# A change to a kernel

A Trainium2 kernel in raw Bass. Each change is traced through the code before it is run; then its result is given, and at the end why.

## The inputs

From the reference program:

~~~python
D_MODEL = 1024
BATCH = 1
SEQ = 512
DEPTH = 2
GRID_W = 64
CTX_LEN = 256
HEAD_DIM = 64
NA_HEADS = 4
NA_ROWS = 8
NA_COLS = 16
MLA_HEADS = 4
MLA_Q_LORA = 256
MLA_KV_LORA = 192
MLA_NOPE = 64
MLA_ROPE = 32
MLA_V = 64
SG_GROUPS = 4
SG_CHUNK = 128
SG_WIDTH = 256
GQA_HEADS = 4
GQA_KV_HEADS = 2
N_BRANCH = 4
BRANCH_WIDTH = 256
FFN_DIM = 2816
CONV_WIDTH = 3
Q_BLOCK = 128
ROPE_THETA = 10000.0
EPS = 1e-6
NEG_INF = -1e30
NA_IN = 3 * NA_HEADS * HEAD_DIM
MLA_IN = MLA_Q_LORA + MLA_KV_LORA + MLA_ROPE
SG_IN = 2 * SG_WIDTH
GQA_IN = (GQA_HEADS + 2 * GQA_KV_HEADS) * HEAD_DIM
IN_WIDTH = NA_IN + MLA_IN + SG_IN + GQA_IN
kernel_name = "hybrid_natten_mla_gmlp_gqa_diffusion_block"
~~~

The reference program's inputs, by name, type and shape:

~~~text
x: float32 [1, 512, 1024]
c: float32 [1, 1024]
ctx: float32 [1, 256, 1024]
c_ctx: float32 [1024]
w_ada: float32 [2, 1024, 6144]
b_ada: float32 [2, 6144]
w_in: float32 [2, 1024, 2272]
na_q_norm: float32 [2, 64]
na_k_norm: float32 [2, 64]
na_rpb: float32 [2, 4, 15, 31]
mla_cq_norm: float32 [2, 256]
mla_ckv_norm: float32 [2, 192]
mla_w_uq: float32 [2, 256, 384]
mla_w_ukv: float32 [2, 192, 512]
mla_q_norm: float32 [2, 96]
mla_k_norm: float32 [2, 96]
sg_v_norm: float32 [2, 256]
sg_w_s: float32 [2, 4, 128, 128]
sg_b_s: float32 [2, 4, 128]
gqa_q_norm: float32 [2, 64]
gqa_k_norm: float32 [2, 64]
w_branch: float32 [2, 4, 256, 1024]
w_gate: float32 [2, 4, 1024, 1024]
b_gate: float32 [2, 4, 1024]
w_out: float32 [2, 1024, 1024]
w_up: float32 [2, 1024, 5632]
conv_w: float32 [2, 3, 5632]
conv_b: float32 [2, 5632]
w_down: float32 [2, 2816, 1024]
~~~

## The kernel

This version passes the check below. Parts that the changes do not touch are left out, as marked.

~~~python
from contextlib import ExitStack
import concourse.bass as bass
from concourse import mybir
F32 = mybir.dt.float32
F32R = mybir.dt.float32r
ALU = mybir.AluOpType
ACT = mybir.ActivationFunctionType
AX = mybir.AxisListType
P = 128
D = 1024
KT = D // P
SEQ, CTX = 512, 256
T = SEQ + CTX
DEPTH = 2
GRID_W = 64
HD = 64
NHEAD = 4
# ... lines 18 to 21 left out
MLA_K = 96
# ... lines 23 to 30 left out
ADA_T = 6 * KT
ADA_1 = 2 * KT
C_NAQ, C_NAK, C_GQ, C_GK, C_MQ, C_MK, C_CQ, C_CKV, C_MK2, C_BG = 0, 1, 2, 3, 4, 5, 6, 8, 10, 11
C_W0, C_W1, C_W2, C_CB = (C_BG + NBR * KT + 2 * FFN_T * i for i in range(4))
N_PAR = C_CB + 2 * FFN_T
M_ONE, M_256, M_192, M_64, M_MLA, M_ID = range(6)
SH1, SC1, G1, SH2, SC2, G2 = (KT * i for i in range(6))
PH_ADA, PH_NORM1, PH_MLA, PH_NA, PH_GS, PH_SG, PH_MERGE, PH_OUT, PH_NORM2, PH_FFN = 0, 1, 2, 4, 6, 8, 9, 10, 11, 12
PHASES = PH_FFN + 2 * len(GROUPS)
ROT_MLA = [(i // 16) * 16 + (i + 8) % 16 for i in range(32)]
ROT_GQA = [(i + 16) % 32 for i in range(32)]
SIGNALS = """
w_hi w_lo block_done sub_gemm phase_pe phase_act phase_dve
ada_used scale_acc mod_step silu_c cc_loaded par_loaded const_loaded sg_loaded bias_loaded mask_loaded mask_step
# ... lines 45 to 51 stand in the diff
class Base:
    def __init__(self):
        self.v = {}
    def __getitem__(self, name):
        return self.v.get(name, 0)
    def advance(self, **counts):
        for name, n in counts.items():
            self.v[name] = self.v.get(name, 0) + n
def width(l):
    return T if l < DEPTH - 1 else SEQ
def mod_tiles(l):
# ... lines 63 to 81 stand in the diff
        self.z = len(src) if z is None else z
def items(kind, l):
    w = width(l)
    if kind == "mla":
        return ([Item("ckv", [(0, 0, P, M_192), (1, 0, HD, M_192)], (0, P), T, C_CKV),
                 Item("kr", [(1, 64, 96, M_MLA)], (64, 96), T, C_MK, rope=2),
                 Item("cq", [(2, 0, P, M_256), (3, 0, P, M_256)], (0, P), w, C_CQ)]
                + [Item("mk", [(4 + h, 0, P, M_64)], (0, P), T, C_MK2, 2 * h, z=2) for h in range(NHEAD // 2)]
                + [Item("mq", [(6 + h, 0, P, M_MLA)], (0, P), w, C_MQ, h, rope=2) for h in range(NHEAD)])
    if kind == "na":
        return ([Item("nq", [(t, 0, P, M_64)], (0, P), w, C_NAQ, t, z=len(segs(w))) for t in range(2)]
                + [Item("nk", [(2 + t, 0, P, M_64)], (0, P), T, C_NAK, t, z=2) for t in range(2)])
# ... lines 94 to 106 left out
def block_of(kind, t):
    if kind == "mla" and t >= 4:
        return (5, False) if t < 6 else (4, t == 9)
    return t, True
def in_counts(kind, l):
    its = items(kind, l)
    n_rope = sum(i.rope is not None for i in its)
    return dict(sq=sum(len(i.src) for i in its), ss=len(its), y0=len(its), y_sq=len(its), newton=2 * len(its),
                in_zn=sum(i.z for i in its), in_hi=4 * (kind == "mla"), in_lo=4 * (kind == "mla"),
# ... lines 116 to 125 stand in the diff
                    gate_add=(NBR - 1) * KT, y_hi=KT, y_lo=KT)
def up_counts(w, n):
    return dict(up_lin=2 * n, up_tap=(2 * len(segs(w)) - 1) * 2 * n, up_conv=2 * n, up_act=n, up_mul=n, up_hi=n,
                up_lo=n)
def hybrid_backbone_kernel(nc, x_in, cc_in, cb_in, w_ada, w_mod, w_all, par, sg_gain, sg_ws, sg_bs, bias_na, mask_na,
# ... lines 131 to 133 left out
    with es:
        def sb(name, shape, dt=F32):
            return es.enter_context(nc.sbuf_tensor(name, shape, dt))
        def sem(name):
            return es.enter_context(nc.semaphore(name))
        XY = sb("XY", [P, KT * T])
        H_hi, H_lo = sb("H_hi", [P, KT, T], F32R), sb("H_lo", [P, KT, T], F32R)
        F_hi, F_lo = sb("F_hi", [P, KT, T], F32R), sb("F_lo", [P, KT, T], F32R)
# ... lines 142 to 144 left out
        TM = sb("TM", [P, 5, T])
        PAR, MOD = sb("PAR", [P, N_PAR]), sb("MOD", [P, 2, ADA_T + ADA_1])
        CC, ADAB = sb("CC", [P, KT, 2]), sb("ADAB", [P, DEPTH * ADA_T])
        SGG, SGW, SGB = sb("SGG", [P, 256]), sb("SGW", [P, NHEAD, P]), sb("SGB", [P, 2, P])
        MT = sb("MT", [P, 6, P])
        ROPE = sb("ROPE", [P, 4, SEQ])
        SM = sb("SM", [P, 64])
        PS = es.enter_context(nc.psum_tensor("PS", [P, 4096], F32))
# ... lines 153 to 160 stand in the diff
        TT = TM[:, 4, :]
        def ra(at, a, b):
            return RA[:, at:at + a * b].rearrange("p (a b) -> p a b", a=a)
        MQ, MK, MV = ra(0, 4, T), ra(3072, 4, T), ra(6144, 6, 256)
        NQ, NK, NV = ra(0, 2, T), ra(1536, 2, T), ra(3072, 6, 256)
        GQ, GK, GV = ra(0, 2, T), ra(1536, 1, T), ra(2304, 6, P)
        SV, SU = ra(3072, 6, 256), ra(4608, 2, T)
        BR, SIG = ra(0, NBR, T), ra(3072, 2, T)
        UA, UG = ra(0, 2, T), ra(1536, 2, T)
# ... lines 170 to 175 left out
        BANKS = PS[:, 0:6 * 512].rearrange("p (b n) -> p b n", b=6)
        def pair(i, w=T):
            return PS[:, 1024 * i:1024 * i + w]
        def bank(i):
            return PS[:, 512 * i:512 * i + 512]
        def colmajor(ap):
            return ap.rearrange("p (c r) -> p r c", c=GRID_W)
        def rowmajor(ap):
            return ap.rearrange("p (r c) -> p r c", c=GRID_W)
        EPSB = SM[:, 63:64]
        def hcm(f, k):
# ... lines 187 to 207 stand in the diff
                return TT
            if it.to == "kr":
                return MK[r0:r1, 0, :]
            return {"mq": MQ, "nq": NQ, "nk": NK, "gq": GQ, "gk": GK}[it.to][r0:r1, it.idx, :]
        def rope_operands(it):
            r0, r1 = (64, 96) if it.to in ("mq", "kr") else it.rows
            d = MQ[r0:r1, it.idx, :] if it.to == "mq" else dest(it)
            return d[:, 0:SEQ], TT[r0:r1, 0:SEQ]
        S = {n: sem(n) for n in SIGNALS}
# ... lines 217 to 222 left out
        def wait(eng, name, value):
            if not isinstance(value, int) or value > 0:
                eng.wait_ge(S[name], value)
        def first(i):
            return isinstance(i, int) and i == 0
        def begin(eng, n, *others):
            for o in others:
                wait(eng, "phase_" + o, n)
# ... lines 231 to 240 left out
        def _(sp):
# ... lines 242 to 267 left out
        def _(pool):
            done_rope = [0]
            def rotate(kind, l):
                tt = nc.gpsimd.tensor_tensor
                for it in items(kind, l):
# ... lines 273 to 278 left out
                    r0, r1 = (64, 96) if it.rope else it.rows
# ... lines 280 to 298 left out
            pool.dma_start(MT[:, :, :], mats_in).then_inc(S["const_loaded"], 16)
            pool.dma_start(ROPE[:, :, :], rope_in).then_inc(S["const_loaded"], 16)
            for l in range(DEPTH):
                p0 = PHASES * l
                if l:
                    begin(pool, p0, "pe", "act", "dve")
                    pool.dma_start(PAR[:, :], par[l]).then_inc(S["par_loaded"], 16)
                    pool.dma_start(x_spill, XY[:, :]).then_inc(S["x_spilled"], 16)
# ... lines 307 to 312 left out
                pool.dma_start(TAB, bias_na[l]).then_inc(S["bias_loaded"], 16)
# ... lines 314 to 325 left out
                pool.wait_ge(S["y_lo"], KT * (l + 1) - 1)
                pool.dma_start(X3[:, 0:KT - 1, 0:w], x3[:, 0:KT - 1, 0:w]).then_inc(S["x_head"], 16)
                begin(pool, p0 + PH_MERGE + 1, "act", "dve")
                pool.dma_start(X3[:, KT - 1, 0:w], x3[:, KT - 1, 0:w]).then_inc(S["x_reloaded"], 16)
        @block.tensor
        def _(pe):
            base = Base()
            done = [0]
            def mm(o, lhsT, rhs, start, stop):
                return nc.tensor.matmul(o, lhsT, rhs, start=start, stop=stop)
            def have_block(b):
                pe.wait_ge(S["w_hi"], b + 1)
                pe.wait_ge(S["w_lo"], b + 1)
            def gemm(pi, w, slot, terms):
                n = len(terms)
                for k, (c, r, m, hi, lo) in enumerate(terms):
                    for q, (x, y) in enumerate(((W_hi, hi), (W_hi, lo), (W_lo, hi))):
                        for s0, sn in segs(w):
                            ins = mm(pair(pi)[0:m, s0:s0 + sn], x[0:r, slot, c:c + m], y[0:r, s0:s0 + sn],
                                     k == 0 and q == 0, k == n - 1 and q == 2)
                return ins
            def gemm_k(pi, w, slot, k, n, hi, lo):
                for q, (x, y) in enumerate(((W_hi, hi), (W_hi, lo), (W_lo, hi))):
                    for s0, sn in segs(w):
                        ins = mm(pair(pi)[:, s0:s0 + sn], x[:, slot, P * k:P * k + P], y[:, k, s0:s0 + sn],
                                 k == 0 and q == 0, k == n - 1 and q == 2)
                return ins
            def two_early_tiles(widths, b):
                n_hi, n_lo = base["norm_hi"] - KT, base["norm_lo"] - KT
                for k in range(KT):
                    for t in range(2):
# ... lines 357 to 361 left out
                        ins = gemm_k(t, widths[t], (b + t) % 2, k, KT, H_hi, H_lo)
                        if k == KT - 1:
                            ins.then_inc(S["block_done"], 1)
# ... lines 365 to 367 left out
            def ada_tile(o, w):
                for k in range(KT):
                    ins = mm(o, w[:, P * k:P * k + P], CC[:, k, :], k == 0, k == KT - 1)
# ... lines 371 to 376 left out
            def norm(ph, w, own_squares=False):
                if not own_squares:
                    begin(pe, ph, "act", "dve")
                    pe.wait_ge(S["sq_sum"], base["sq_sum"] + KT - 1)
                    for s0, sn in segs(w):
                        ins = mm(pair(3)[:, s0:s0 + sn], MT[:, M_ONE, :], TT[:, s0:s0 + sn], True, True)
# ... lines 383 to 386 left out
                for k in range(KT):
                    pe.wait_ge(S["sq"], base["sq"] + k + 1)
                    for s0, sn in segs(w):
                        ins = mm(pair(3)[:, s0:s0 + sn], MT[:, M_ONE, :], SQ[k % 2][:, s0:s0 + sn],
# ... lines 391 to 393 left out
            def statistic(its, i):
# ... lines 395 to 398 left out
                o0, o1 = it.rows
                for s0, sn in segs(it.w):
                    for q, (_, r0, r1, mat) in enumerate(it.src):
                        ins = mm(pair(3)[o0:o1, s0:s0 + sn], MT[r0:r1, mat, o0:o1],
                                 SQ[(c + q) % 2][r0:r1, s0:s0 + sn], q == 0, q == len(it.src) - 1)
                ins.then_inc(S["ss"], 1)
            def in_phase(kind, l, ph):
# ... lines 406 to 438 left out
                if kind == "mla":
                    first, n_blocks, kg, nv, x_hi, x_lo = 5, 1, 2, 256, F_hi, F_lo
                elif kind == "na":
                    first, n_blocks, kg, nv, x_hi, x_lo = 4, 2, 4, 256, H_hi, H_lo
                else:
                    first, n_blocks, kg, nv, x_hi, x_lo = 3, 4, 2, 384, H_hi, H_lo
                for g in range(n_blocks):
                    b = b0 + first + g
                    have_block(b)
                    for tb in order:
                        if g == 0 and tb % 2 == 0:
                            i = max(n for n, x in enumerate(its) if any(s[0] == p_last[tb // 2] for s in x.src))
                            pe.wait_ge(S["in_zn"], base["in_zn"] + sum(x.z for x in its[:i + 1]))
                        for kk in range(kg):
# ... lines 453 to 464 left out
                            ins = mm(bank(tb)[:, 0:nv], th, wl, False, last)
                    ins.then_inc(S["block_done"], 1)
                done[0] = b0 + first + n_blocks
                if kind == "gs":
                    pe.wait_ge(S["tok_copy"], base["tok_copy"] + 2)
                    for t in range(2):
                        b = done[0]
                        have_block(b)
                        gemm(t, width(l), b % 2, H_TERMS).then_inc(S["block_done"], 1)
                        done[0] += 1
                base.advance(**in_counts(kind, l))
# ... lines 476 to 523 stand in the diff
                n_ch = width(l) // P
                pe.wait_ge(S["sg_vn"], base["sg_vn"] + n_ch)
                for g in range(2):
                    for n in range(n_ch):
                        for e in range(2):
                            gg = 2 * g + e
                            ins = mm(pair(g)[HD * e:HD * e + HD, P * n:P * n + P], SV[:, n, HD * gg:HD * gg + HD],
                                     SGW[:, gg, :], True, True)
                    ins.then_inc(S["sg_mix"], 1)
                base.advance(sg_vn=n_ch, sg_mix=2)
            def merge(l, ph):
                begin(pe, ph, "act", "dve")
                w, b0 = width(l), done[0]
                def body(i, _):
                    for u in range(2):
                        b = b0 + (NBR + 1) * u
                        have_block(i * 10 + b)
                        for r in range(NBR):
                            wait(pe, "br_copy", i * 8 + (base["br_copy"] + NBR * u + r - 1))
                            gemm(2 + r % 2, w, b % 2, f_terms([256 * r, 256 * r + P], 2 * r)).then_inc(
                                S["sub_gemm" if r < NBR - 1 else "block_done"], 1)
                        for r in range(NBR):
                            b += 1
                            have_block(i * 10 + b)
                            wait(pe, "gate_sig", i * 8 + (base["gate_sig"] + NBR * u + r - 1))
# ... lines 549 to 552 left out
            def out_tiles(ph, w, k_tiles, free, made, pair_read, n_read):
# ... lines 554 to 556 left out
                for k in range(k_tiles):
                    pe.wait_ge(S[made], base[made] - k_tiles + k + 1)
                    ins = gemm_k(0, w, b0 % 2, k, k_tiles, F_hi, F_lo)
# ... lines 560 to 616 left out
        def _(act):
            base = Base()
            done = [0]
            def op(o, i, func, **kw):
                return nc.scalar.activation(o, i, func, **kw)
# ... lines 622 to 628 left out
            def norm(ph, w, sc, sh, own_squares=False):
# ... lines 630 to 644 left out
                for k in range(KT):
# ... lines 646 to 649 left out
                    for c, (s0, sn) in enumerate(segs(w)):
                        ins = op(v[:, s0:s0 + sn], SQ[k % 2][:, s0:s0 + sn], ACT.Identity,
                                 scale=MOD[:, c, sc + k:sc + k + 1], bias=MOD[:, c, sh + k:sh + k + 1])
# ... lines 653 to 656 left out
            def in_phase(kind, l, ph):
# ... lines 658 to 661 left out
                for what, t in events(kind):
# ... lines 663 to 685 left out
                    r0, r1 = it.rows
                    act.wait_ge(S["ss"], base["ss"] + t + 1)
                    y, r = Y0[t % 2][r0:r1, 0:it.w], RT[t % 2][r0:r1, 0:it.w]
                    wait(act, "newton", base["newton"] + 2 * (t - 1) if t >= 2 else 0)
# ... lines 690 to 692 left out
                    if t >= 2:
                        act.wait_ge(S["in_zn"], base["in_zn"] + sum(x.z for x in its[:t - 1]))
                    op(r, y, ACT.Square).then_inc(S["y_sq"], 1)
                    if it.to in ("cq", "ckv"):
                        for q, (_, s0, s1, _) in enumerate(it.src):
                            n_hi += 1
                            act.wait_ge(S["in_zn"], base["in_zn"] + sum(x.z for x in its[:t]) + q + 1)
                            op(F_hi[s0:s1, 3 + n_hi, 0:it.w], TT[s0:s1, 0:it.w], ACT.Copy).then_inc(S["in_hi"], 1)
                if kind == "mla":
                    act.wait_ge(S["rope_step"], base["rope_step"] + 3)
                    for h in range(1, NHEAD):
                        op(MK[64:96, h, :], MK[64:96, 0, :], ACT.Copy).then_inc(S["kr_copy"], 1)
                first, n_blocks = {"mla": (5, 1), "na": (4, 2), "gs": (3, 4)}[kind]
                for g in range(n_blocks):
                    used(0, 0, b0 + first + g)
                done[0] = b0 + first + n_blocks
                if kind == "gs":
                    op(GV[:, :, :], BANKS[:, :, 0:P], ACT.Copy).then_inc(S["tok_copy"], 1)
                    op(SV[:, :, :], BANKS[:, :, P:P + 256], ACT.Gelu_apprx_tanh).then_inc(S["tok_copy"], 1)
                    for t in range(2):
                        used(0, 0, done[0])
                        op(SU[:, t, 0:width(l)], pair(t, width(l)), ACT.Gelu_apprx_tanh).then_inc(S["sg_u"], 1)
                        done[0] += 1
                else:
                    op((MV if kind == "mla" else NV)[:, :, :], BANKS[:, :, 0:256], ACT.Copy).then_inc(S["tok_copy"], 1)
# ... lines 718 to 751 stand in the diff
                n_ch = width(l) // P
                for n in range(n_ch):
                    op(TM[:, n // 3, 256 * (n % 3):256 * (n % 3) + 256], SV[:, n, :], ACT.Square, accum_out=SM[:, n:n + 1]).then_inc(S["sg_sq"], 1)
                act.wait_ge(S["sg_sq"], base["sg_sq"] + n_ch)
                op(SM[:, 8:8 + n_ch], SM[:, 0:n_ch], ACT.Abs_reciprocal_sqrt, scale=1.0 / 256, bias=EPSB
                   ).then_inc(S["sg_y0"], 1)
                w = width(l)
                for g in range(2):
                    act.wait_ge(S["sg_o"], base["sg_o"] + g + 1)
                    op(F_hi[:, 4 + g, 0:w], TM[:, 2 + g, 0:w], ACT.Copy).then_inc(S["sg_hi"], 1)
                base.advance(sg_sq=n_ch, sg_y0=1, sg_o=2, sg_hi=2)
            def merge(l, ph):
# ... lines 764 to 769 left out
                def split_y(k):
                    act.wait_ge(S["gate_add"], base["gate_add"] + 3 * (k + 1))
                    op(F_hi[:, k, 0:w], X3[:, k, 0:w], ACT.Copy).then_inc(S["y_hi"], 1)
                def body(i, last):
                    for u in range(2):
                        b = b0 + (NBR + 1) * u
                        for r in range(NBR):
# ... lines 777 to 780 left out
                            wait(act, "gate_mul", i * 8 + (base["gate_mul"] + NBR * (u - 1) + r + 1)
                                 if not first(i) or u else 0)
                            op(BR[:, r, 0:w], pair(2 + r % 2, w), ACT.Copy).then_inc(S["br_copy"], 1)
                        if first(i) and u == 0 and l < DEPTH - 1:
                            silu_c(1)
                        for r in range(NBR):
# ... lines 787 to 790 left out
                            op(SIG[:, r % 2, 0:w], pair(r % 2, w), ACT.Sigmoid,
                               bias=PAR[:, bass.ds(i * 2 + (u + C_BG + KT * r), 1)]).then_inc(S["gate_sig"], 1)
# ... lines 793 to 813 left out
            def ffn(l, ph):
                w = width(l)
                for g, n in enumerate(GROUPS):
                    begin(act, ph + 2 * g, "pe", "dve")
                    b0, t0 = done[0], sum(GROUPS[:g])
                    def body(i, _):
                        for u in range(4):
# ... lines 821 to 824 left out
                            op((UA, UG)[gate][:, s, 0:w], pair(u, w), ACT.Identity,
                               scale=PAR[:, bass.ds(i * 2 + (C_W1 + col), 1)],
                               bias=PAR[:, bass.ds(i * 2 + (C_CB + col), 1)]).then_inc(S["up_lin"], 1)
# ... lines 828 to 867 left out
        def _(dve):
            base = Base()
            done = [0]
            def tt(o, a, b, f):
                return nc.vector.tensor_tensor(o, a, b, f)
            def stt(o, a, s, b, f0, f1):
                return nc.vector.scalar_tensor_tensor(o, a, s, b, f0, f1)
            def sub(o, a, hi):
                return tt(o, a, hi.bitcast(F32), ALU.subtract)
            def split_lo(slot, n_hi):
                dve.wait_ge(S["w_hi"], n_hi)
                sub(W_lo[:, slot, :], W_st[:, slot, :], W_hi[:, slot, :]).then_inc(S["w_lo"], 1)
# ... lines 880 to 883 left out
            def newton(r0, r1, w, n, ss):
# ... lines 885 to 888 left out
                stt(t, m, EPS, t, ALU.add, ALU.mult).then_inc(S["newton"], 1)
                dve.wait_ge(S["newton"], b + 1)
                stt(t, t, -3.0, y, ALU.add, ALU.mult).then_inc(S["newton"], 1)
                dve.wait_ge(S["newton"], b + 2)
            n_mod = [0]
            def one_plus_scale(c):
                m = MOD[:, :, c:c + KT]
                nc.vector.tensor_scalar(m, m, 1.0, -0.5, ALU.add, ALU.mult).then_inc(S["mod_step"], 1)
                n_mod[0] += 1
# ... lines 898 to 906 stand in the diff
                    dve.wait_ge(scale_loaded[j % 2], 16 * (j // 2 + 1))
                    for c in range(2):
                        if j == 0:
                            dve.wait_ge(S["cb_silu"], c + 1)
                        wait(dve, "scale_acc", 2 * j + c)
                        nc.vector.tensor_tensor_reduce(SCALE_P, SCALE_W[j % 2], CB[c], 1.0, 0.0, ALU.mult, ALU.add,
# ... lines 913 to 916 left out
                v = PS[:, 0:2 * KT].rearrange("p (j c) -> p c j", c=2)
                for c in range(2):
                    m = MOD[:, c, SC1:SC1 + KT]
                    tt(m, m, ADAB[:, SC1:SC1 + KT], ALU.add).then_inc(S["mod_step"], 1)
                    tt(MOD[:, c, SH1:SH1 + KT], v[:, c, :], ADAB[:, SH1:SH1 + KT], ALU.add
                       ).then_inc(S["mod_step"], 1)
                n_mod[0] += 4
                dve.wait_ge(S["mod_step"], n_mod[0])
            def norm(ph, w, own_squares=False):
                begin(dve, ph, "pe", "act")
                newton(0, P, w, 0, base["ss"] + (KT if own_squares else 1))
                def lo(k):
                    dve.wait_ge(S["norm_hi"], base["norm_hi"] + k + 1)
                    sub(H_lo[:, k, 0:w], (Y0[0], TT)[k % 2][:, 0:w], H_hi[:, k, 0:w]).then_inc(S["norm_lo"], 1)
                for k in range(KT):
                    wait(dve, "norm_v", base["norm_v"] + k - 1 if k >= 2 else 0)
                    tt(SQ[k % 2][:, 0:w], X3[:, k, 0:w], RT[0][:, 0:w], ALU.mult).then_inc(S["norm_u"], 1)
# ... lines 934 to 937 left out
            def in_phase(kind, l, ph):
# ... lines 939 to 941 left out
                for what, t in events(kind):
# ... lines 943 to 955 left out
                    r0, r1 = it.rows
                    rt = RT[t % 2]
                    newton(r0, r1, it.w, t, base["ss"] + t + 1)
                    for q, (tile, s0, s1, _) in enumerate(it.src):
# ... lines 960 to 971 left out
                        elif kind == "na":
                            stt(colmajor(d[:, 0:SEQ]), rowmajor(src[r0:r1, 0:SEQ]), gain, rowmajor(rt[r0:r1, 0:SEQ]),
                                ALU.mult, ALU.mult).then_inc(S["in_zn"], 1)
# ... lines 975 to 978 left out
                        elif it.to == "mk":
                            for h in range(2):
                                e0, e1 = HD * h, HD * (h + 1)
                                stt(MK[0:HD, it.idx + h, :], src[e0:e1, 0:T], PAR[e0:e1, it.gain:it.gain + 1],
                                    rt[e0:e1, 0:T], ALU.mult, ALU.mult).then_inc(S["in_zn"], 1)
# ... lines 984 to 988 left out
                    if it.rope is not None:
                        dve.wait_ge(S["in_zn"], base["in_zn"] + z)
                        dl, s = rope_operands(it)
                        wait(dve, "in_lo", base["in_lo"] + n_lo)
                        wait(dve, "rope_step", base["rope_step"] + 3 * n_rope)
                        nc.vector.stream_shuffle(s, dl, ROT_MLA if it.rope else ROT_GQA).then_inc(S["rope_shuf"], 1)
                        n_rope += 1
                if kind == "mla":
                    dve.wait_ge(S["bias_loaded"], 16 * (l + 1))
                    dve.wait_ge(S["mask_loaded"], 16 * (l + 1))
                    for h in range(NHEAD):
                        tt(TAB[:, h, :], TAB[:, h, :], MASK, ALU.add).then_inc(S["mask_step"], 1)
                    dve.wait_ge(S["mask_step"], NHEAD * (l + 1))
                first, n_blocks = {"mla": (5, 1), "na": (4, 2), "gs": (3, 6)}[kind]
                for g in range(n_blocks):
                    used(0, 0, b0 + first + g)
                done[0] = b0 + first + n_blocks
# ... lines 1006 to 1052 stand in the diff
                w, n_ch = width(l), width(l) // P
                c = [base["sg_step"]]
                ms, y, t = SM[:, 0:n_ch], SM[:, 8:8 + n_ch], SM[:, 16:16 + n_ch]
                def step(ins):
                    ins.then_inc(S["sg_step"], 1)
                    c[0] += 1
# ... lines 1059 to 1061 left out
                step(nc.vector.tensor_scalar(ms, ms, 1.0 / 256, EPS, ALU.mult, ALU.add))
                step(tt(t, ms, y, ALU.mult))
# ... lines 1064 to 1068 left out
                for g in range(2):
# ... lines 1070 to 1073 left out
                    tt(o, o, SU[:, g, 0:w], ALU.mult).then_inc(S["sg_o"], 1)
                for g in range(2):
                    dve.wait_ge(S["sg_hi"], base["sg_hi"] + g + 1)
                    sub(F_lo[:, 4 + g, 0:w], TM[:, 2 + g, 0:w], F_hi[:, 4 + g, 0:w]).then_inc(S["sg_lo"], 1)
# ... lines 1078 to 1132 left out
            def out_tiles(w, gate, name, last_phase=False, squares=False, reloads=0):
                b0 = done[0]
                def body(i, final):
                    for u in range(2):
# ... lines 1137 to 1139 left out
                        for c, (s0, sn) in enumerate(segs(w)):
                            x = XY[:, bass.ds(i * (2 * T) + (u * T + s0), sn)]
                            ins = stt(x, pair(u)[:, s0:s0 + sn], MOD[:, c, bass.ds(i * 2 + (gate + u), 1)], x,
# ... lines 1143 to 1250 left out
    blocks, pars, sgg, sgw, sgb, bias = [], [], [], [], [], []
# ... lines 1252 to 1293 left out
        ft = lambda v: v.reshape(-1, P).T
# ... lines 1295 to 1319 left out
    for e, (first, dim, rows) in enumerate(((0, HD, P), (64, 32, 96))):
# ... lines 1321 to 1340 left out
~~~

## The check

Each version is built for the chip and then run in the instruction-level simulator with its race detector on. The run must end, and the outputs must be finite and agree with the reference within bounds. A version can fail by a data race, a semaphore race, a deadlock, NaN or inf, wrong values, a read of memory that it has not written, or a refusal by the build. The simulator fills memory that was never written with NaN and refuses most reads of bytes that still belong to an earlier tile.

## Change 1, to the kernel above

~~~diff
--- before.py
+++ after.py
@@ -45,7 +45,7 @@
 adab_loaded cb_silu mod_acc mod_fold x_loaded sq_sum x_head x_reloaded x_spilled out_stored
 sq ss y0 newton norm_u norm_v norm_hi norm_lo
 y_sq in_zn in_hi in_lo h_perm rope_shuf rope_step kr_copy tok_done tok_copy
-scores s_tab s_max s_nm s_exp s_rinv s_norm s_tr s_pt s_pv s_hi s_lo
+scores s_tab s_max s_exp s_rinv s_norm s_tr s_pt s_pv s_hi s_lo
 sg_u sg_sq sg_y0 sg_step sg_vn sg_mix sg_add sg_o sg_hi sg_lo
 br_copy gate_sig gate_mul gate_add y_hi y_lo out_add
 up_lin up_tap up_conv up_act up_mul up_hi up_lo down_add""".split()
@@ -63,19 +63,33 @@
     return (ADA_T, 2) if l < DEPTH - 1 else (ADA_T - ADA_1, 1)
 def segs(w):
     return [(0, SEQ), (SEQ, CTX)] if w == T else [(0, SEQ)]
-def tasks(kind, l):
+class Unit:
+    def __init__(self, pair, heads, q0, keys, table):
+        self.pair, self.heads, self.q0, self.keys, self.table = pair, heads, q0, keys, table
+        self.n = sum(n for _, n in keys)
+        self.groups = [(a, min(a + 4, 2 * self.n // P)) for a in range(0, 2 * self.n // P, 4)]
+    def column(self, c):
+        for k0, n in self.keys:
+            if c < n:
+                return k0 + c, n - c
+            c -= n
+def units(kind, l):
     out = []
-    for h in range(NHEAD):
+    for p, heads in enumerate(((0, 3), (1, 2)) if kind == "gs" else ((0, 1), (2, 3))):
         for j in range(SEQ // P):
             if kind == "na":
                 k0, n, tc = NA_WIN[j]
-                out.append((h, j * P, [(k0, n), (SEQ, CTX)], tc))
+                out.append(Unit(p, heads, j * P, [(SEQ, CTX), (k0, n)], tc))
             else:
-                out.append((h, j * P, [(0, SEQ), (SEQ, CTX)], None))
+                out.append(Unit(p, heads, j * P, [(0, T)], None))
         if width(l) == T:
             for j in range(CTX // P):
-                out.append((h, SEQ + j * P, [(SEQ, CTX)], None))
+                out.append(Unit(p, heads, SEQ + j * P, [(SEQ, CTX)], None))
     return out
+def stores(kind):
+    return 2 if kind == "gs" else 1
+def groups_before(us, u):
+    return sum(len(x.groups) for x in us[:u])
 class Item:
     def __init__(self, to, src, rows, w, gain, idx=0, rope=None, z=None):
         self.to, self.src, self.rows, self.w, self.gain, self.idx, self.rope = to, src, rows, w, gain, idx, rope
@@ -116,10 +130,10 @@
                 rope_shuf=n_rope, rope_step=3 * n_rope, kr_copy=3 * (kind == "mla"),
                 sub_gemm=5 * (kind == "mla"), h_perm=2 * KT * (kind == "na"), tok_copy=2 if kind == "gs" else 1, sg_u=2 * (kind == "gs"))
 def att_counts(kind, l):
-    ts = tasks(kind, l)
-    n = len(ts)
-    return dict(scores=n, s_max=n, s_nm=n, s_exp=n, s_rinv=n, s_norm=n, s_tr=n, s_pt=n, s_pv=n, s_hi=n, s_lo=n,
-                s_tab=sum(t[3] is not None for t in ts))
+    us = units(kind, l)
+    n, g = len(us), groups_before(us, len(us))
+    return dict(scores=n, s_max=n, s_exp=2 * n, s_rinv=2 * n, s_norm=2 * n, s_tr=g, s_pt=g, s_pv=n,
+                s_hi=stores(kind) * n, s_lo=stores(kind) * n, s_tab=2 * sum(x.table is not None for x in us))
 def norm_counts(own_squares):
     return dict(sq=KT, ss=KT if own_squares else 1, y0=1, y_sq=1, newton=2, norm_u=KT, norm_v=KT, norm_hi=KT, norm_lo=KT)
 MERGE_COUNTS = dict(sub_gemm=3 * KT, br_copy=NBR * KT, gate_sig=NBR * KT, gate_mul=NBR * KT,
@@ -153,8 +167,9 @@
         X3 = XY[:, :].rearrange("p (k t) -> p k t", k=KT)
         TAB = XY[:, 0:NHEAD * NAW].rearrange("p (h n) -> p h n", h=NHEAD)
         MASK = XY[:, NHEAD * NAW:(NHEAD + 1) * NAW]
-        PB = [XY[:, 3584 + T * i:3584 + T * (i + 1)] for i in range(2)]
-        PT = [XY[:, 5120:5120 + T], TM[:, 0, :]]
+        TMA = TM[:, :, :].rearrange("p a t -> p (a t)")
+        PB = [[XY[:, 3584 + T * i:3584 + T * (i + 1)] for i in range(2)], [XY[:, 5120:5120 + T], TM[:, 4, :]]]
+        PT = [TMA[:, 2 * T * i:2 * T * (i + 1)] for i in range(2)]
         SQ = [TM[:, 0, :], TM[:, 1, :]]
         Y0 = [TM[:, 2, :], XY[:, 4480:4480 + T]]
         RT = [TM[:, 3, :], XY[:, 4480 + T:4480 + 2 * T]]
@@ -187,21 +202,29 @@
             if k < 6:
                 return f[:, 4:8, :].rearrange("p a t -> p (a t)")[:, SEQ * k:SEQ * (k + 1)]
             return f[:, 0:2, :].rearrange("p a t -> p (a t)")[:, SEQ * (k - 6):SEQ * (k - 5)]
-        def f_store(f, ft, o0, q0, kind):
+        def f_store(f, ft, r0, r1, q0, kind):
             if kind == "na" and q0 < SEQ:
-                return f[o0:o0 + HD, ft, 0:SEQ].rearrange("p (r c) -> p c r", c=GRID_W)[:, q0 // 8:q0 // 8 + 16, :]
-            return f[o0:o0 + HD, ft, q0:q0 + P]
-        def ps_out(j, o0, q0, kind):
-            o = bank(6 + j % 2)[o0:o0 + HD, 0:P]
+                return f[r0:r1, ft, 0:SEQ].rearrange("p (r c) -> p c r", c=GRID_W)[:, q0 // 8:q0 // 8 + 16, :]
+            return f[r0:r1, ft, q0:q0 + P]
+        def score_set(u, n):
+            return PS[:, 1536 * (u % 2):1536 * (u % 2) + 2 * T].rearrange("p (h t) -> p h t", h=2)[:, :, 0:n]
+        def f_pairs(f, unit, kind):
+            if kind == "gs":
+                spots = [(HD * (h % 2), HD * (h % 2) + HD, 6 + h // 2) for h in unit.heads]
+            else:
+                spots = [(0, P, (2 if kind == "mla" else 0) + unit.pair)]
+            return [(f_store(f, ft, r0, r1, unit.q0, kind), ps_out(r0, r1, unit.q0, kind)) for r0, r1, ft in spots]
+        def ps_out(r0, r1, q0, kind):
+            o = bank(7)[r0:r1, 0:P]
             return o.rearrange("p (c r) -> p c r", r=8) if kind == "na" and q0 < SEQ else o
         def operands(kind, h):
             if kind == "mla":
-                return MQ[0:MLA_K, h, :], MK[0:MLA_K, h, :], MV, HD * h, HD * (h % 2), 2 + h // 2
+                return MQ[0:MLA_K, h, :], MK[0:MLA_K, h, :], MV, HD * h
             r = HD * (h % 2)
             if kind == "na":
-                return NQ[r:r + HD, h // 2, :], NK[r:r + HD, h // 2, :], NV, HD * h, r, h // 2
+                return NQ[r:r + HD, h // 2, :], NK[r:r + HD, h // 2, :], NV, HD * h
             g = HD * (h // 2)
-            return GQ[g:g + HD, h % 2, :], GK[g:g + HD, 0, :], GV, g, r, 6 + h // 2
+            return GQ[g:g + HD, h % 2, :], GK[g:g + HD, 0, :], GV, g
         def dest(it):
             r0, r1 = it.rows
             if it.to in ("cq", "ckv"):
@@ -476,48 +499,58 @@
             def attention(kind, l, ph):
                 begin(pe, ph, "act", "dve")
                 wait(pe, "rope_step", base["rope_step"])
-                ts = tasks(kind, l)
-                def scores(j):
-                    h, q0, keys, _ = ts[j]
-                    wait(pe, "s_exp", base["s_exp"] + j - 1 if j >= 2 else 0)
-                    q, k, *_ = operands(kind, h)
-                    c = 0
-                    for k0, n in keys:
-                        a = 0
-                        while a < n:
-                            m = min(n - a, 512 - (c + a) % 512)
-                            ins = mm(pair(j % 2)[:, c + a:c + a + m], q[:, q0:q0 + P], k[:, k0 + a:k0 + a + m],
-                                     True, True)
-                            a += m
-                        c += n
+                us = units(kind, l)
+                def chunk(u, i, c, n):
+                    q, k, *_ = operands(kind, us[u].heads[i])
+                    q0, k0 = us[u].q0, us[u].column(c)[0]
+                    a = 1536 * (u % 2) + T * i + c
+                    return mm(PS[:, a:a + n], q[:, q0:q0 + P], k[:, k0:k0 + n], True, True)
+                def scores(u):
+                    wait(pe, "s_exp", base["s_exp"] + 2 * (u - 1) if u >= 2 else 0)
+                    n = us[u].n
+                    if kind == "mla":
+                        for i in range(2):
+                            for c, m in ((0, 512), (512, 256)) if i == 0 else ((0, 256), (256, 512)):
+                                if c < n:
+                                    ins = chunk(u, i, c, min(m, n - c))
+                    else:
+                        for c in range(0, n, 256):
+                            for i in range(2):
+                                ins = chunk(u, i, c, min(256, n - c))
                     ins.then_inc(S["scores"], 1)
-                def transposes(j):
-                    pe.wait_ge(S["s_norm"], base["s_norm"] + j + 1)
-                    wait(pe, "s_pt", base["s_pt"] + j)
-                    for t in range(sum(n for _, n in ts[j][2]) // P):
-                        ins = nc.tensor.transpose(pair(2)[:, P * t:P * t + P], PB[j % 2][:, P * t:P * t + P],
-                                                  MT[:, M_ID, :])
+                def transposes(u, g):
+                    first, stop = us[u].groups[g]
+                    nk = us[u].n // P
+                    pe.wait_ge(S["s_norm"], base["s_norm"] + 2 * u + (2 if stop > nk else 1))
+                    wait(pe, "s_pt", base["s_pt"] + groups_before(us, u) + g)
+                    for t in range(first, stop):
+                        p = PB[u % 2][t // nk]
+                        ins = nc.tensor.transpose(bank(6)[:, P * (t - first):P * (t - first) + P],
+                                                  p[:, P * (t % nk):P * (t % nk) + P], MT[:, M_ID, :])
                     ins.then_inc(S["s_tr"], 1)
-                def values(j):
-                    h, q0, keys, _ = ts[j]
-                    pe.wait_ge(S["s_pt"], base["s_pt"] + j + 1)
-                    wait(pe, "s_lo", base["s_lo"] + j - 1 if j >= 2 else 0)
-                    _, _, v, c, o0, _ = operands(kind, h)
-                    kts = [(k0 + a) // P for k0, n in keys for a in range(0, n, P)]
-                    for t, kt in enumerate(kts):
-                        ins = mm(bank(6 + j % 2)[o0:o0 + HD, 0:P], v[:, kt, c:c + HD], PT[j % 2][:, P * t:P * t + P],
-                                 t == 0, t == len(kts) - 1)
+                def values(u):
+                    pe.wait_ge(S["s_pt"], base["s_pt"] + groups_before(us, u + 1))
+                    wait(pe, "s_lo", base["s_lo"] + stores(kind) * u)
+                    nk = us[u].n // P
+                    for t in range(nk):
+                        kt = us[u].column(P * t)[0] // P
+                        for i, h in enumerate(us[u].heads):
+                            _, _, v, c = operands(kind, h)
+                            o0 = HD * (h % 2)
+                            ins = mm(bank(7)[o0:o0 + HD, 0:P], v[:, kt, c:c + HD],
+                                     PT[u % 2][:, P * (nk * i + t):P * (nk * i + t) + P], t == 0, t == nk - 1)
                     ins.then_inc(S["s_pv"], 1)
                 scores(0)
                 scores(1)
-                scores(2)
-                transposes(0)
-                for j in range(len(ts)):
-                    if j + 3 < len(ts):
-                        scores(j + 3)
-                    if j + 1 < len(ts):
-                        transposes(j + 1)
-                    values(j)
+                for u in range(len(us)):
+                    transposes(u, 0)
+                    if u:
+                        values(u - 1)
+                    if u + 2 < len(us):
+                        scores(u + 2)
+                    for g in range(1, len(us[u].groups)):
+                        transposes(u, g)
+                values(len(us) - 1)
                 base.advance(**att_counts(kind, l))
             def gating(l, ph):
                 begin(pe, ph, "act", "dve")
@@ -718,34 +751,37 @@
                 base.advance(**in_counts(kind, l))
             def attention(kind, l, ph):
                 begin(act, ph, "pe", "dve")
-                ts = tasks(kind, l)
-                scale = MLA_K ** -0.5 if kind == "mla" else HD ** -0.5
-                def exp(j):
-                    n = sum(x[1] for x in ts[j][2])
-                    act.wait_ge(S["s_nm"], base["s_nm"] + j + 1)
-                    if j >= 2:
-                        act.wait_ge(S["s_tr"], base["s_tr"] + j - 1)
-                    op(PB[j % 2][:, 0:n], pair(j % 2, n), ACT.Exp, scale=scale, bias=SM[:, 36 + j % 4:37 + j % 4],
-                       accum_out=SM[:, 40 + j % 4:41 + j % 4]).then_inc(S["s_exp"], 1)
-                def store_hi(j):
-                    act.wait_ge(S["s_pv"], base["s_pv"] + j + 1)
-                    _, _, _, _, o0, ft = operands(kind, ts[j][0])
-                    q0 = ts[j][1]
-                    op(f_store(F_hi, ft, o0, q0, kind), ps_out(j, o0, q0, kind), ACT.Copy).then_inc(S["s_hi"], 1)
-                def copy_pt(j):
-                    n = sum(x[1] for x in ts[j][2])
-                    act.wait_ge(S["s_tr"], base["s_tr"] + j + 1)
-                    wait(act, "s_pv", base["s_pv"] + j - 1 if j >= 2 else 0)
-                    op(PT[j % 2][:, 0:n], pair(2, n), ACT.Copy).then_inc(S["s_pt"], 1)
-                exp(0)
-                exp(1)
-                copy_pt(0)
-                for j in range(len(ts)):
-                    if j + 2 < len(ts):
-                        exp(j + 2)
-                    if j + 1 < len(ts):
-                        copy_pt(j + 1)
-                    store_hi(j)
+                us = units(kind, l)
+                def exp(u, i):
+                    n, e = us[u].n, 2 * (u % 2) + i
+                    act.wait_ge(S["s_max"], base["s_max"] + u + 1)
+                    if u >= 2:
+                        act.wait_ge(S["s_tr"], base["s_tr"] + groups_before(us, u - 1))
+                    op(PB[u % 2][i][:, 0:n], score_set(u, n)[:, i, :], ACT.Exp, bias=SM[:, 32 + e:33 + e],
+                       accum_out=SM[:, 40 + e:41 + e]).then_inc(S["s_exp"], 1)
+                def store_hi(u):
+                    act.wait_ge(S["s_pv"], base["s_pv"] + u + 1)
+                    for o, ps in f_pairs(F_hi, us[u], kind):
+                        op(o, ps, ACT.Copy).then_inc(S["s_hi"], 1)
+                def copy_pt(u, g):
+                    first, stop = us[u].groups[g]
+                    act.wait_ge(S["s_tr"], base["s_tr"] + groups_before(us, u) + g + 1)
+                    wait(act, "s_pv", base["s_pv"] + u - 1 if u >= 2 else 0)
+                    op(PT[u % 2][:, P * first:P * stop], bank(6)[:, 0:P * (stop - first)], ACT.Copy
+                       ).then_inc(S["s_pt"], 1)
+                exp(0, 0)
+                exp(0, 1)
+                for u in range(len(us)):
+                    copy_pt(u, 0)
+                    if u + 1 < len(us):
+                        exp(u + 1, 0)
+                    if u:
+                        store_hi(u - 1)
+                    if u + 1 < len(us):
+                        exp(u + 1, 1)
+                    for g in range(1, len(us[u].groups)):
+                        copy_pt(u, g)
+                store_hi(len(us) - 1)
                 base.advance(**att_counts(kind, l))
             def gating(l, ph):
                 begin(act, ph, "pe", "dve")
@@ -898,9 +934,11 @@
                 dve.wait_ge(S["mod_step"], n_mod[0])
             def halve_gains(l):
                 dve.wait_ge(S["par_loaded"], 16 * (l + 1))
-                g = PAR[:, 0:C_BG]
-                nc.vector.tensor_scalar_mul(g, g, -0.5).then_inc(S["mod_step"], 1)
-                n_mod[0] += 1
+                for a, b, x in ((C_NAQ, C_NAK, HD ** -0.5), (C_NAK, C_GQ, 1.0), (C_GQ, C_GK, HD ** -0.5),
+                                (C_GK, C_MQ, 1.0), (C_MQ, C_MK, MLA_K ** -0.5), (C_MK, C_BG, 1.0)):
+                    g = PAR[:, a:b]
+                    nc.vector.tensor_scalar_mul(g, g, -0.5 * x).then_inc(S["mod_step"], 1)
+                n_mod[0] += 6
                 dve.wait_ge(S["mod_step"], n_mod[0])
             def ada():
                 for j in range(KT):
@@ -1006,47 +1044,46 @@
                 base.advance(**in_counts(kind, l))
             def attention(kind, l, ph):
                 begin(dve, ph, "pe", "act")
-                ts = tasks(kind, l)
-                scale = MLA_K ** -0.5 if kind == "mla" else HD ** -0.5
+                us = units(kind, l)
                 n_tab = [0]
-                def maximum(j):
-                    h, _, keys, tc = ts[j]
-                    n = sum(x[1] for x in keys)
-                    dve.wait_ge(S["scores"], base["scores"] + j + 1)
-                    if tc is not None:
-                        m, n_tab[0] = keys[0][1], n_tab[0] + 1
-                        stt(pair(j % 2, m), TAB[:, h, tc:tc + m], 1.0 / scale, pair(j % 2, m), ALU.mult, ALU.add
-                            ).then_inc(S["s_tab"], 1)
+                def maximum(u):
+                    x, e = us[u], 2 * (u % 2)
+                    dve.wait_ge(S["scores"], base["scores"] + u + 1)
+                    if x.table is not None:
+                        m = x.keys[1][1]
+                        for i, h in enumerate(x.heads):
+                            s = score_set(u, x.n)[:, i, CTX:CTX + m]
+                            tt(s, TAB[:, h, x.table:x.table + m], s, ALU.add).then_inc(S["s_tab"], 1)
+                        n_tab[0] += 2
                         dve.wait_ge(S["s_tab"], base["s_tab"] + n_tab[0])
-                    nc.vector.reduce_max(SM[:, 32 + j % 4:33 + j % 4], pair(j % 2, n), AX.X).then_inc(S["s_max"], 1)
-                    dve.wait_ge(S["s_max"], base["s_max"] + j + 1)
-                    nc.vector.tensor_scalar_mul(SM[:, 36 + j % 4:37 + j % 4], SM[:, 32 + j % 4:33 + j % 4], -scale
-                                                ).then_inc(S["s_nm"], 1)
-                def store_lo(j):
-                    dve.wait_ge(S["s_hi"], base["s_hi"] + j + 1)
-                    _, _, _, _, o0, ft = operands(kind, ts[j][0])
-                    q0 = ts[j][1]
-                    sub(f_store(F_lo, ft, o0, q0, kind), ps_out(j, o0, q0, kind), f_store(F_hi, ft, o0, q0, kind)
-                        ).then_inc(S["s_lo"], 1)
-                def normalise(j):
-                    n = sum(x[1] for x in ts[j][2])
-                    dve.wait_ge(S["s_exp"], base["s_exp"] + j + 1)
-                    r = SM[:, 44 + j % 4:45 + j % 4]
-                    nc.vector.reciprocal(r, SM[:, 40 + j % 4:41 + j % 4]).then_inc(S["s_rinv"], 1)
-                    dve.wait_ge(S["s_rinv"], base["s_rinv"] + j + 1)
-                    nc.vector.tensor_scalar_mul(PB[j % 2][:, 0:n], PB[j % 2][:, 0:n], r).then_inc(S["s_norm"], 1)
+                    nc.vector.tensor_reduce(SM[:, 32 + e:34 + e], score_set(u, x.n), AX.X, ALU.max, negate=True
+                                            ).then_inc(S["s_max"], 1)
+                def store_lo(u):
+                    dve.wait_ge(S["s_hi"], base["s_hi"] + stores(kind) * (u + 1))
+                    for (lo, ps), (hi, _) in zip(f_pairs(F_lo, us[u], kind), f_pairs(F_hi, us[u], kind)):
+                        sub(lo, ps, hi).then_inc(S["s_lo"], 1)
+                def normalise(u, i):
+                    n, e = us[u].n, 2 * (u % 2) + i
+                    dve.wait_ge(S["s_exp"], base["s_exp"] + 2 * u + i + 1)
+                    r = SM[:, 44 + e:45 + e]
+                    nc.vector.reciprocal(r, SM[:, 40 + e:41 + e]).then_inc(S["s_rinv"], 1)
+                    dve.wait_ge(S["s_rinv"], base["s_rinv"] + 2 * u + i + 1)
+                    p = PB[u % 2][i][:, 0:n]
+                    nc.vector.tensor_scalar_mul(p, p, r).then_inc(S["s_norm"], 1)
                 maximum(0)
                 maximum(1)
-                normalise(0)
-                maximum(2)
-                for j in range(len(ts)):
-                    if j + 1 < len(ts):
-                        normalise(j + 1)
-                    if j + 3 < len(ts):
-                        maximum(j + 3)
-                    if j:
-                        store_lo(j - 1)
-                store_lo(len(ts) - 1)
+                normalise(0, 0)
+                normalise(0, 1)
+                for u in range(len(us)):
+                    if u + 1 < len(us):
+                        normalise(u + 1, 0)
+                    if u:
+                        store_lo(u - 1)
+                    if u + 2 < len(us):
+                        maximum(u + 2)
+                    if u + 1 < len(us):
+                        normalise(u + 1, 1)
+                store_lo(len(us) - 1)
                 base.advance(**att_counts(kind, l))
             def gating(l, ph):
                 begin(dve, ph, "pe", "act")
~~~

### Trace

1. Hunks in order.
- SIGNALS loses `s_nm`.
- `tasks` becomes `Unit`/`units`: two heads per unit, with transpose groups of four 128-blocks.
- `att_counts` gets new totals.
- `PB` becomes four buffers (XY 3584, 4352, 5120, and TM row 4). `PT` becomes TM rows 0-1 and 2-3.
- Helpers: `score_set` (banks 0-2 or 3-5), `f_pairs`, `ps_out` (bank 7), and a shorter `operands`.
- PE attention: `chunk`, `scores`, `transposes` (bank 6), `values` (bank 7).
- ACT attention: two exps per unit, grouped `copy_pt`, `store_hi`.
- `halve_gains`: six multiplies instead of one, with the softmax scale folded into the query gains.
- DVE attention: table add, negated reduce, `store_lo`, and normalise per head.

2. Does `Unit` keep columns and keys aligned? For na, `[(SEQ, CTX), (k0, n)]` puts context in columns 0-255 and the window from 256. `column(0)` gives 512 and `column(256)` gives k0. The table add uses `CTX:CTX + m` with `m = x.keys[1][1]`, which is the window. `values` reads `column(P * t)[0] // P`, the same order. Chunks are 256 wide, so none straddles the boundary at 256. NA_WIN is left out; its alignment to 128 was already needed by the old `kts` line.

3. Do the score writes stay inside banks? mla, n=768: head 0 takes 0-511 (bank 0) and 512-767 (bank 1). Head 1 takes 768-1023 (bank 1) and 1024-1535 (bank 2). With n=256 only the first piece of each head is issued, in banks 0 and 1. The odd set starts at 1536, which is bank 3. Every matmul is start and stop at once, so clearing bits in shared bank 1 loses no data.

4. na and gs heads sit on rows 0-63 and 64-127, so two row tiles may run together. The Trainium skill's PSUM page says different row tiles must not write one bank at once. Issue order for 768 is: head a bank 0, b bank 1, a bank 0, b bank 2, a bank 1, b bank 2. Neighbours always differ in bank. Could the second (b, bank 1) meet the fifth (a, bank 1)? The fifth uses the third's rows, and matmuls complete in program order, so the second has ended. A 128-wide tail keeps the same banks. The gs pairing (0,3),(1,2) gives g=0/64 and 64/0, again distinct row tiles.

5. `values` interleaves two accumulation groups in bank 7. Head parities give o0 0 and 64 (gs: heads 0,3 and 1,2 likewise), so each group owns two quadrants. `first_mm` clears only the written quadrants, so neither group disturbs the other. Both use K=128, so they are column tiles, not row tiles. The output places agree: gs ft `6 + h // 2`, mla `2 + pair`, na `pair`.

6. Reuse of PSUM.
- Set u%2: `scores(u)` waits s_exp ≥ 2(u-1). At u=2 that is 2, both exps of unit 0, which themselves followed that unit's reduce.
- Bank 6: `transposes(u,g)` waits s_pt ≥ groups_before + g; for u=1, g=0 with n=768 that is 3, every earlier copy.
- Bank 7: `values(u)` waits s_lo ≥ stores·u, two per unit for gs, and s_lo follows s_hi.

No two engines meet in a bank.

7. Reuse of SBUF.
- PB[u%2]: exp(u) waits s_tr ≥ groups_before(u-1), so at u=2 with n=768 it waits for 3, all transposes of unit 0.
- PT[u%2]: `copy_pt` waits s_pv ≥ u-1, so at u=2 it waits for values(0).
- SM 32-35: maximum(u) follows scores(u), which follows exp(u-2), the reader of the bias.
- SM 40-47: exp(u) follows s_tr, which follows s_norm of u-2, so the old sums and reciprocals are used up. The reciprocal's same-engine read is fenced by s_rinv.

8. TM row 4 is also `TT`, which the Pool engine uses in `rotate`. Could exp(1,1) overwrite it too soon? ACT's `begin` does not name Pool. PE does `wait(pe, "rope_step", base["rope_step"])` after the in-phase advance, before scores(0). exp needs s_max, s_max needs scores, and `copy_pt` also follows PE. The chain closes it. Later phases start through `begin`, and Pool's next rotation follows DVE's shuffle.

9. The space: TMA has 3840 columns, with PT using 0-3071 and PB 3072-3839. XY 5120-5887 was PT before and lies within 6144. No overlap appears.

10. Transposes with n=768: nk=6, groups (0,4),(4,8),(8,12), needing s_norm 1, 2, 2 above 2u. With n=256: nk=2, group (0,4), stop 4 > 2, needing 2. With n=640: (0,4),(4,8),(8,10). Block t reads head t//nk, and `values` reads `nk * i + t`: consistent.

11. Is there a cycle? Unit 0, with n=768:
- PE scores(0), scores(1).
- DVE max(0), max(1).
- ACT exps of unit 0.
- DVE norms of unit 0.
- PE tr(0,0).
- ACT copy(0,0), exp(1,0), exp(1,1). These need s_max 2, which is given.
- PE scores(2) needs s_exp 2, then tr(0,1), tr(0,2) with the copies.
- DVE norm(1,0), max(2) on scores(2), norm(1,1).

Middle, u=2, with n=768:
- PE tr(2,0) needs s_norm 5 and s_pt 6.
- values(1) needs store_lo(0), which DVE issued in its trip 1 after norm(2,0).
- ACT exp(3,0) needs max(3) from DVE trip 1.
- store_hi(1) needs values(1).
- DVE store_lo(1) follows norm(3,0).

Each edge reaches back to an earlier point. In a one-group unit, tr(u,0) needs norm(u,1), issued in DVE trip u-1 after max(u+1); that needs scores(u+1) in PE trip u-1, whose s_exp 2u comes from ACT trip u-2. Last: PE values(last), ACT store_hi(last), DVE store_lo(last), with totals matching `att_counts`.

12. Scale: gain columns 0, 2, 4 get HD^-0.5, HD^-0.5, MLA_K^-0.5, and the rest 1. Ranges 0-1 through 5-11 tile 0:C_BG. The query gain enters before the linear rotation. Old exp(scale·(s + TAB/scale)) equals the new exp(s' + TAB). `n_mod` rises by 6 for six increments. Hidden waits on `mod_step` elsewhere cannot be judged.

13. Operand legality: the table add has one PSUM input. The reduce reads [P,2,n] and writes [P,2], and `negate=True` gives the exp bias directly. Its argument order cannot be checked in the printed lines. `store_lo` takes one PSUM and one SBUF input. No printed line still uses `tasks` or `s_nm`.

14. No fault stands. The riskiest new access is exp into TM row 4, closed by PE's `rope_step` wait through scores and s_max; next are the row-tiled score chunks, closed by the bank alternation. Left-out lines and the `tensor_reduce` signature remain as doubt. The forecast is a pass.

Verdict before the run: it passes the check (chance of passing: 81 in 100).

### Result

The version failed with a data race.

~~~text
PsumBankConflict: PSUM bank conflict (core 0): PE WRITE(PS) and the earlier PE WRITE(PS) both use PSUM bank 4, partitions 0-31, and nothing orders them: the earlier instruction is PE instruction #1016 and engine PE is only synchronized with PE instructions through #1010. PSUM collision: two Tensor Engine matmuls from different row tiles (stationary operands at SBUF partitions 64 and 0, tiling mode 64x128) write the same PSUM bank quadrant (partitions 0-127 and 0-127) without ordering. The PE array runs different row tiles of one tiling mode concurrently; on trn2 this is NRT error 1004 (PSUM_COLLISION) at 4 or more fp32 columns per matmul and silently wrong sums at 1-2 columns.
Prior Instruction I-1547 :  PE Matmult out=[dt.float32@PS_set+2304:[[4096, 128], [1, 256]]] in=[dt.float32@RA_set+493568:[[7680, 64], [1, 256]], dt.float32@RA_set+491648:[[7680, 64], [1, 128]]] start_tensor_calc=True stop_tensor_calc=True tile_size=(64, 128) tile_position=(64, 0) 
Current Instruction I-1550 :  PE Matmult out=[dt.float32@PS_set+2048:[[4096, 128], [1, 128]]] in=[dt.float32@RA_set+1792:[[7680, 64], [1, 128]], dt.float32@RA_set+128:[[7680, 64], [1, 128]]] start_tensor_calc=True stop_tensor_calc=True tile_size=(64, 128) tile_position=(0, 0) 
~~~

## Trying a fix

The message pairs two score chunks of one unit. The odd set starts at 1536, so I-1547 at 2304 is `i` = 1, `c` = 0, and I-1550 at 2048 is `i` = 0, `c` = 512. Its width of 128 makes `n` 640. Both lie in bank 4 (2048-2559), with stationary rows 64 and 0. The change's stride `T * i` lets the heads share the middle bank. Step 4 raised this pair but dismissed it on program order, which does not order different row tiles' PSUM writes. A repair needs a completion wait or an explicit drain between the second and fifth chunks. Separate banks would take 4 per set, leaving none for `transposes` and `values`. The same wait covers bank 1 and gs; mla's heads both start at row 0.

~~~diff
--- before.py
+++ after.py
@@ -46,5 +46,5 @@
 sq ss y0 newton norm_u norm_v norm_hi norm_lo
 y_sq in_zn in_hi in_lo h_perm rope_shuf rope_step kr_copy tok_done tok_copy
-scores s_tab s_max s_exp s_rinv s_norm s_tr s_pt s_pv s_hi s_lo
+scores s_row s_tab s_max s_exp s_rinv s_norm s_tr s_pt s_pv s_hi s_lo
 sg_u sg_sq sg_y0 sg_step sg_vn sg_mix sg_add sg_o sg_hi sg_lo
 br_copy gate_sig gate_mul gate_add y_hi y_lo out_add
@@ -517,5 +517,10 @@
                         for c in range(0, n, 256):
                             for i in range(2):
+                                if i == 0 and c == 512:
+                                    pe.wait_ge(S["s_row"], base["s_row"])
                                 ins = chunk(u, i, c, min(256, n - c))
+                                if i == 1 and c == 0 and n > 512:
+                                    base.advance(s_row=1)
+                                    ins.then_inc(S["s_row"], 1)
                     ins.then_inc(S["scores"], 1)
                 def transposes(u, g):
~~~

The fifth chunk now waits for the second to complete, and no other pair of row tiles shares a bank within a unit. Each counted increment precedes its wait, and the next is issued after it, so neither a deadlock nor a semaphore race arises. The new semaphore takes the place of the removed `s_nm`. Doubt remains over later na or gs faults that this one hid, and over left-out `mod_step` waits after six increments. A pass is likely. Chance of passing: 83 in 100.

The patched version passed the check.

The run confirms that the counted wait removes the reported pair, and that no second fault stopped the check; the patched version was not run on a chip. The patch cures the fault and keeps the two-head units. It gives up the overlap of the fifth and sixth chunks with the second in na and gs units of more than 512 keys. Neither na's nor gs's wait was tested alone. The try's "A repair needs a completion wait" is too strong for gs: `g = HD * (h // 2)` puts heads 0 and 1 on one row tile and heads 2 and 3 on the other, so pairing them that way would leave one row tile per unit. That pairing was not run.

## Why change 1 failed

The rule is on the Trainium skill's PSUM page: different row tiles must not access one PSUM bank at the same time, and software has to synchronise them. Issue order on the tensor engine is not that synchronisation; a wait on the earlier matmul's own increment is.

The old kernel wrote one head per `pair(j % 2)`, so neighbouring scores lay in different banks, and it reused a pair only after waiting on `s_exp`.

The same page reports error 1004 for such an overlap at 4 or more fp32 columns. Whether this pair, with two matmuls between, overlaps in time on a chip was not run.

The trace in hindsight. Step 4 asked the right question, "Could the second (b, bank 1) meet the fifth (a, bank 1)?", and closed it with "The fifth uses the third's rows, and matmuls complete in program order, so the second has ended." That takes for granted that the fifth starts only after the third has completed. The Trainium skill's TensorE page orders starts and ends, but has back-to-back matmuls overlap drain with fill and row tiles run concurrently, so ordered ends are not a wait.

The printed loop had no `wait_ge` between `c == 0` and `c == 512`. The step's bank list was right. Its "64/0" for the gs pair (1,2) was a slip: `g = HD * (h // 2)` gives 0 and 64 there as well, still distinct row tiles. Step 14 then called these chunks "closed by the bank alternation", although step 4 had itself found a shared bank.

To carry over. When two heads from different row tiles pack their scores into adjoining PSUM ranges, list the bank and quadrants of every chunk. Where two row tiles of one tiling mode write the same bank and quadrant, require a semaphore wait that orders the two writes, directly or through another engine, or an explicit drain between them; otherwise keep the row tiles in separate banks.
